# A change to a kernel

A Trainium2 kernel in Tile. Each change is traced through the code before it is run; then its result is given, and at the end why.

## The inputs

From the reference program:

~~~python
D_MODEL = 1024
BATCH = 1
SEQ = 256
DEPTH = 1
HEAD_DIM = 64
RWKV_HEADS = 8
RWKV_WIDTH = RWKV_HEADS * HEAD_DIM
ATT_HEADS = 8
ATT_WIDTH = ATT_HEADS * HEAD_DIM
IDX_HEADS = 8
IDX_DIM = 64
DECAY_RANK = 64
AAA_RANK = 64
GATE_RANK = 128
MAX_TOPK = 256
Q_BLOCK = 128
ROPE_THETA = 10000.0
D_FF = ((8 * D_MODEL // 3 + 255) // 256) * 256
NORM_EPS = 1e-6
LNX_EPS = 64e-5
RWKV_COLS = 3 * RWKV_WIDTH + DECAY_RANK + AAA_RANK + GATE_RANK
ATT_COLS = 3 * ATT_WIDTH
IDX_COLS = IDX_HEADS * IDX_DIM + IDX_DIM + IDX_HEADS
GATE_COLS = 2 * D_MODEL
IN_COLS = RWKV_COLS + ATT_COLS + IDX_COLS + GATE_COLS
GDN_HEADS = 8
GDN_DK = 128
GDN_DV = 128
GDN_CONV = 4
GDN_CHUNK = 64
DIL_PATTERN = ((128, 1), (512, 4), (2048, 16))
DIL_HEADS_PER_GROUP = 4
DIL_HD = 128
DIL_BLOCK = 128
N_EXPERTS = 64
TOP_K = 8
N_GROUPS = 8
TOPK_GROUPS = 4
D_EXPERT = 256
D_SHARED = 256
ROUTE_SCALE = 2.5
MOE_TOKEN_BLOCK = 512
EPS = 1e-6
GDN_QK_W = GDN_HEADS * GDN_DK
GDN_V_W = GDN_HEADS * GDN_DV
def setup_inputs(seed=0):
    out = dict(first_inputs(seed))
    for name, value in second_inputs(seed + 1).items():
        if name != "x":
            out[name + "_2"] = value
    return out
def setup_inputs(seed=0):
    import zlib
    import numpy as np
    out = dict(_drawn_inputs(seed))
    spreads = {}
    factors = {'k_k': 4.288,
     'lnx_b': 3.96,
     'g_mix_2': 2.706,
     'gdn_norm_g_2': 3.918,
     'dil_q_norm_g_2': 5.75,
     'dil_k_norm_g_2': 4.901}
    for name, (base, spread) in spreads.items():
        noise = np.random.default_rng([zlib.crc32(name.encode()), seed]).standard_normal(out[name].shape)
        drawn = base * np.exp(spread * noise) if base else spread * noise
        out[name] = __import__('jax').numpy.asarray(drawn.astype(out[name].dtype))
    for name, factor in factors.items():
        out[name] = (out[name] * factor).astype(out[name].dtype)
    return out
~~~

## The kernel

This version passes the check below. Parts that the changes do not touch are left out, as marked.

~~~python
from contextlib import ExitStack
import numpy as np
import concourse.bass as bass
import concourse.tile as tile
from concourse import mybir
F32 = mybir.dt.float32
F32R = mybir.dt.float32r
AF = mybir.ActivationFunctionType
ALU = mybir.AluOpType
AX = mybir.AxisListType
PSUM = bass.MemoryType.PSUM
D = 1024
S = 256
NB = D // 128
NEG = -1.0e30
MARK = -3.3e38
NW = 3
NR2 = 20
NSTAT = 4
NA = 12
KAPPA = float(np.exp(-0.5))
class Cols:
    def __init__(self):
        self.parts, self.at, self.n = [], {}, 0
    def add(self, name, a):
        a = np.asarray(a)
        if a.shape[0] < 128:
            a = np.concatenate([a, np.zeros((128 - a.shape[0],) + a.shape[1:], a.dtype)], 0)
        a = a.reshape(128, -1)
        self.at[name] = (self.n, a.shape[1])
        self.parts.append(a)
        self.n += a.shape[1]
    def array(self):
        return np.ascontiguousarray(np.concatenate(self.parts, 1))
def constants():
# ... lines 36 to 41 left out
    lev = []
# ... lines 43 to 46 left out
    c.add("cos", np.tile(np.cos(ang), (4, 1)).astype(f))
    c.add("sin", np.tile(np.concatenate([-np.sin(ang), np.sin(ang)], 0), (2, 1)).astype(f))
# ... lines 49 to 87 left out
    m.add("ltie", np.tile((np.arange(64)[None, :] < np.arange(64)[:, None]).astype(f), (2, 1)))
    m.add("iota", np.tile(np.arange(128, dtype=f), (128, 1)))
    add = np.zeros(64, f)
    add[:NSTAT] = 1.0e6 * (NSTAT - np.arange(NSTAT))
    m.add("keyrow", np.tile(add, (128, 1)))
    m.add("keycol", np.tile(add, 2)[:, None])
    m.add("ecol", np.where(p < 64, p, 0).astype(f)[:, None])
    m.add("cap", np.tile(np.where(np.arange(64) < NA, 128, 64).astype(f), (128, 1)))
    return c0, c, d, m
def fcols(v):
    v = np.asarray(v)
    return np.ascontiguousarray(v.reshape(-1, 128).T)
def wgroups(w, cols):
    k, n = w.shape
    return np.ascontiguousarray(
        w.reshape(k // 128, 128, n // cols, cols).transpose(2, 1, 0, 3).reshape(n // cols, 128, -1))
def lay_out(inp):
    A = {}
    P = Cols()
    x = np.asarray(inp["x"]).reshape(S, D)
    A["xT"] = np.ascontiguousarray(x.T.reshape(NB, 128, S).transpose(1, 0, 2).reshape(128, -1))
    w_in = np.asarray(inp["w_in"])
    rw, at, ix = 1792, 1792 + 1536, 1792 + 1536 + 584
    A["w_in"] = wgroups(np.concatenate([w_in[:, :at + 512], w_in[:, ix:]], 1), 256)
# ... lines 112 to 151 left out
    return A, P.at, cat
def body(tc, A, pat, cat, taps=None, upto=99):
    with ExitStack() as es:
        _body(es, tc, A, pat, cat, taps or {}, upto)
def _body(es, tc, A, pat, cat, taps, upto):
    nc = tc.nc
    pool = lambda name, bufs=1: es.enter_context(tc.tile_pool(name=name, bufs=bufs))
    cp = pool("const")
    wp = pool("wts")
    ap_ = pool("act")
    ps = es.enter_context(tc.tile_pool(name="ps", bufs=1, space=PSUM))
    xT = ap_.tile([128, NB, S], F32, name="hT", tag="s0", bufs=1)
    nc.sync.dma_start(out=xT.rearrange("p a b -> p (a b)"), in_=A["xT"])
    par = cp.tile(list(A["params"].shape), F32, name="par")
    nc.scalar.dma_start(out=par, in_=A["params"])
    cst = {}
    def load_consts(pool_, i):
        cst[i] = pool_.tile(list(A["consts%d" % i].shape), F32, name="cst%d" % i)
        nc.scalar.dma_start(out=cst[i], in_=A["consts%d" % i])
    load_consts(cp, 0)
    ones = cp.tile([128, 128], F32, name="ones")
    nc.vector.memset(ones, 1.0)
    def pcol(name, j=0, n=1):
        o = pat[name][0] + j
        return par[:, o:o + n]
    def cc(name, rows=128):
        i, o, n = cat[name]
        return cst[i][0:rows, o:o + n]
    ident = cc("ident")
    epsd = cp.tile([128, 4], F32, name="epsd")
    for i, v in enumerate((1e-6, 64e-5)):
        nc.vector.memset(epsd[:, i:i + 1], v)
    def tap(name, t):
        if name in taps:
            nc.sync.dma_start(out=taps[name], in_=t)
    def pt(tag, name, bufs):
        return ps.tile([128, 512], F32, name=name, tag=tag, bufs=bufs)
    def wload(src):
        n = src.shape[-1]
        t = wp.tile([128, 2048], F32, name="w", tag="w", bufs=NW)
        nc.sync.dma_start(out=t[:, :n], in_=src)
        return t[:, :n]
    def wsplit(w):
        out = []
        for o in range(0, w.shape[-1], 1024):
            x = w[:, o:min(o + 1024, w.shape[-1])]
            n = x.shape[-1]
            hi = wp.tile([128, 1024], F32R, name="wh", tag="wh", bufs=3)
            lo = wp.tile([128, 1024], F32R, name="wl", tag="wl", bufs=3)
            nc.scalar.copy(hi[:, :n], x)
            nc.vector.tensor_sub(lo[:, :n], x, hi[:, :n].bitcast(F32))
            out.append((hi[:, :n], lo[:, :n]))
        return out
    def wblocks(src, cols):
        for hi, lo in wsplit(wload(src)):
            for o in range(0, hi.shape[-1], cols):
                yield hi[:, o:o + cols], lo[:, o:o + cols]
    def mm3(out, lhs, rhs, first, last):
        (lh, ll), (rh, rl) = lhs, rhs
        kw = dict(skip_group_check=True)
        nc.tensor.matmul(out, lh, rh, start=first, stop=False, **kw)
        nc.tensor.matmul(out, lh, rl, start=False, stop=False, **kw)
        nc.tensor.matmul(out, ll, rh, start=False, stop=last, **kw)
    def dense_pair(src, u, nk=NB, m=256):
        p = pt("d", "dps", 4)
        for k, (wh, wl) in enumerate(wblocks(src, m)):
            for i in range((m + 127) // 128):
                c = slice(128 * i, min(m, 128 * (i + 1)))
                mm3(p[0:c.stop - c.start, 256 * i:256 * (i + 1)], (wh[:, c], wl[:, c]), (u[0][:, k, :], u[1][:, k, :]),
                    k == 0 and i == 0, k == nk - 1)
        return p
    def split_act(src, nblk, name, bufs=1):
        hi = ap_.tile([128, nblk, S], F32R, name=name + "h", tag=name + "h", bufs=bufs)
        lo = ap_.tile([128, nblk, S], F32R, name=name + "l", tag=name + "l", bufs=bufs)
        for b in range(nblk):
            nc.scalar.copy(hi[:, b, :], src[:, b, :])
            nc.vector.tensor_sub(lo[:, b, :], src[:, b, :], hi[:, b, :].bitcast(F32))
        return hi, lo
    def rms_scaled(h, gcol, out):
        sq = ap_.tile([128, NB, S], F32, name="sq", tag="s1", bufs=1)
        p = pt("d", "nps", 4)
        for b in range(NB):
            nc.scalar.activation(sq[:, b, :], h[:, b, :], AF.Square)
            nc.tensor.matmul(p[:, 0:S], ones, sq[:, b, :], start=b == 0, stop=b == NB - 1)
        sd = ap_.tile([128, S], F32, name="sd", tag="sd", bufs=1)
        nc.scalar.activation(sd, p[:, 0:S], AF.Sqrt, scale=1.0 / D, bias=epsd[:, 0:1])
        rs = ap_.tile([128, S], F32, name="rs", tag="rs", bufs=1)
        nc.vector.reciprocal(rs, sd)
        for b in range(NB):
            nc.vector.scalar_tensor_tensor(out[:, b, :], h[:, b, :], gcol(b), rs, op0=ALU.mult, op1=ALU.mult)
    def rms(h, gname, out):
        rms_scaled(h, lambda b: pcol(gname, b), out)
    u = ap_.tile([128, NB, S], F32, name="u", tag="s1", bufs=1)
    rms(xT, "norm1_g", u)
    uu = split_act(u, NB, "u")
    mx = es.enter_context(ExitStack())
    rp = mx.enter_context(tc.tile_pool(name="rwkv", bufs=1))
    load_consts(rp, 1)
    halves = (slice(0, 64), slice(64, 128))
    fl = lambda t: t.rearrange("p a b -> p (a b)")
    ck = lambda t: t.rearrange("p j (c t) -> p j c t", t=64)
    hc = lambda h: slice(64 * h, 64 * (h + 1))
    r2 = lambda name: rp.tile([128, 2, S], F32, name=name, tag="r2", bufs=NR2)
    r128 = lambda name: r2(name).rearrange("p a (b x) -> p (a b) x", x=128)
    omm = rp.tile([128, 14], F32, name="omm")
    nc.vector.tensor_scalar(omm, pcol("tshift_mu", 0, 14), -1.0, 1.0, op0=ALU.mult, op1=ALU.add)
    oka = rp.tile([128, 4], F32, name="oka")
    nc.vector.tensor_scalar(oka, pcol("k_a", 0, 4), -1.0, 1.0, op0=ALU.mult, op1=ALU.add)
    low = [fl(r2("low%d" % i)) for i in range(2)]
    for i in range(2):
        nc.scalar.dma_start(out=low[i], in_=A["lowrank"][:, 512 * i:512 * (i + 1)])
    def shift_group(g, dst):
        p = dense_pair(A["w_in"][g], uu)
        for i in range(2):
            j = 2 * g + i
            q = p[:, 256 * i:256 * (i + 1)]
            d = dst[:, i, :]
            nc.scalar.activation(d, q, AF.Copy, scale=omm[:, j:j + 1])
            nc.vector.scalar_tensor_tensor(d[:, 1:], q[:, 0:S - 1], pcol("tshift_mu", j), d[:, 1:],
                                           op0=ALU.mult, op1=ALU.add)
    def solve(ring, lev, NT, X, XT, nu, want):
        idb = ident.unsqueeze(1).to_broadcast([128, nu, 128])
        for li in range(6):
            last = li == 5
            nm = ring("nm").rearrange("p a (b c d) -> p (a b) c d", c=2, d=64)
            lm = cc(lev)[:, 128 * li:128 * (li + 1)].rearrange("p (a b) -> p a b", a=2)
            nc.gpsimd.tensor_tensor(nm, NT.unsqueeze(2).to_broadcast([128, nu, 2, 64]),
                                    lm.unsqueeze(1).to_broadcast([128, nu, 2, 64]), op=ALU.mult)
            nm = nm.rearrange("p u a b -> p u (a b)")
            def prod(lhs, rhs):
                p = pt("c", "sps", 4)
                for q in range(nu):
                    nc.tensor.matmul(p[:, 128 * q:128 * (q + 1)], lhs[:, q, :], rhs(q), start=True, stop=True)
                return p[:, 0:128 * nu].rearrange("p (u x) -> p u x", x=128)
            if li == 0:
                p = prod(nm, lambda q: ident)
                nc.vector.tensor_tensor(X, p, idb, op=ALU.add)
                nc.vector.tensor_tensor(XT, nm, idb, op=ALU.add)
                continue
            p = prod(nm, lambda q: X[:, q, :])
            T1 = ring("T1").rearrange("p a (b x) -> p (a b) x", x=128)
            nc.scalar.copy(T1, p)
            pX = prod(XT, lambda q: T1[:, q, :]) if not last or want == "X" else None
            pT = prod(T1, lambda q: XT[:, q, :]) if not last or want == "XT" else None
            if pX is not None:
                nc.vector.tensor_tensor(X, X, pX, op=ALU.add)
            if pT is not None:
                nc.vector.tensor_tensor(XT, XT, pT, op=ALU.add)
    lor0 = r2("lor0")
    shift_group(6, lor0)
    lor = rp.tile([128, 2, S], F32, name="lor")
    sgd = rp.tile([128, S], F32, name="sgd")
# ... lines 304 to 308 left out
    def rwkv(g, yT):
# ... lines 310 to 327 left out
        nc.scalar.activation(fl(Pv), fl(cpv), AF.Exp, scale=-KAPPA)
        nc.scalar.activation(fl(iP), fl(cum), AF.Exp, scale=KAPPA)
        nc.scalar.activation(fl(PP), fl(cum), AF.Exp, scale=-KAPPA)
        PC = rp.tile([128, 2, 4], F32, name="PC", tag="PC", bufs=2)
        nc.scalar.copy(PC, ck(PP)[:, :, :, 63])
        kk = r2("kk")
        kn = rp.tile([128, S], F32, name="kn", tag="t1", bufs=4)
        nc.gpsimd.memset(kn, 0.0)
        p = pt("c", "kps", 4)
        for j in range(2):
            nc.scalar.activation(kk[:, j, :], k[:, j, :], AF.Copy, scale=pcol("k_k", 2 * g + j))
            ksq = rp.tile([128, S], F32, name="ksq", tag="t1", bufs=4)
# ... lines 340 to 354 left out
        for j in range(2):
            rk = rp.tile([128, S], F32, name="rk", tag="t1", bufs=4)
# ... lines 357 to 360 left out
        zr = rp.tile([128, 2, 4, 2, 2, 64], F32, name="zr", tag="zr", bufs=1)
        nc.gpsimd.memset(zr[0:64, :, :, 1].rearrange("p a c b t -> p (a c) (b t)"), 0.0)
        nc.gpsimd.memset(zr[64:128, :, :, 0].rearrange("p a c b t -> p (a c) (b t)"), 0.0)
        for i, hf in enumerate(halves):
            for j in range(2):
                nc.vector.scalar_tensor_tensor(zr[hf, j, :, i, 0, :], ck(kk)[hf, j], -1.0, ck(Pv)[hf, j],
                                               op0=ALU.mult, op1=ALU.mult)
                nc.vector.tensor_tensor(zr[hf, j, :, i, 1, :], ck(r)[hf, j], ck(PP)[hf, j], op=ALU.mult)
        bh, kh = aa, km
        nc.vector.tensor_mul(fl(bh), fl(kk), fl(aa))
        nc.vector.tensor_mul(fl(bh), fl(bh), fl(iP))
        nc.vector.tensor_mul(fl(kh), fl(km), fl(iP))
        bp, kp = r2("bp"), r2("kp")
        for j in range(2):
            pc = PC[:, j, :].unsqueeze(2).to_broadcast([128, 4, 64])
            nc.gpsimd.tensor_tensor(ck(bp)[:, j], ck(bh)[:, j], pc, op=ALU.mult)
            nc.gpsimd.tensor_tensor(ck(kp)[:, j], ck(kh)[:, j], pc, op=ALU.mult)
        VT = rp.tile([128, 2, 2, 256], F32, name="VT", tag="VT", bufs=1)
        for i, hf in enumerate(halves):
            nc.gpsimd.memset(VT[hf, :, 1 - i, :], 0.0)
        BT, KT = r2("BT"), r2("KT")
        for n in range(2):
            tk = slice(128 * n, 128 * (n + 1))
            for src, dst in ((v, VT), (bp, BT), (kp, KT)):
                p = pt("c", "tps", 4)
                for j in range(2):
                    nc.tensor.transpose(p[:, 128 * j:128 * (j + 1)], src[:, j, tk], ident)
                if dst is VT:
                    for i, hf in enumerate(halves):
                        nc.scalar.copy(VT[hf, n, i, :], p[hf, 0:256])
                else:
                    nc.scalar.copy(dst[:, n], p[:, 0:256])
        MB = rp.tile([128, 2, 4, 2, 64], F32, name="MB", tag="MB", bufs=1)
        MK = rp.tile([128, 2, 4, 2, 64], F32, name="MK", tag="MK", bufs=1)
        rwm = cc("rwm").unsqueeze(1).to_broadcast([128, 4, 128])
        XT = rp.tile([128, 2, 4, 128], F32, name="XT", tag="XT", bufs=1)
        for n in range(2):
            for src, dst in ((bh, MB), (kh, MK)):
                p = pt("c", "mps", 4)
                for j in range(2):
                    for i, hf in enumerate(halves):
                        c = 2 * n + i
                        nc.tensor.matmul(p[hf, 256 * j:256 * (j + 1)], src[:, j, 64 * c:64 * (c + 1)],
                                         zr[:, j, c].rearrange("p a b t -> p (a b t)"), start=True, stop=True)
                nc.vector.tensor_tensor(dst[:, n].rearrange("p u a b -> p u (a b)"),
                                        p.rearrange("p (u x) -> p u x", x=128), rwm, op=ALU.mult)
            X = r128("X")
            solve(r2, "levt", MB[:, n, :, 0, :], X, XT[:, n], 4, "XT")
        Y, SAz = r2("Y"), r2("SAz")
        Wt = rp.tile([128, 256], F32, name="Wt", tag="t1", bufs=4)
        nc.gpsimd.memset(Wt, 0.0)
        nc.gpsimd.memset(SAz, 0.0)
        ST = None
        for c in range(4):
# ... lines 415 to 417 left out
            for h in range(4):
                nc.tensor.matmul(p[hf, hc(h)], MK[:, n, h, 0, :], VT[:, n, i, hc(h)], start=True, stop=c == 0)
                if c:
                    nc.tensor.matmul(p[hf, hc(h)], zr[:, h // 2, c, h % 2, 0, :], ST[:, h // 2, :], start=False, stop=True)
# ... lines 422 to 426 left out
            SN = None
            if c < 3:
# ... lines 429 to 435 left out
                SN = rp.tile([128, 2, 64], F32, name="SN", tag="SN", bufs=3)
# ... lines 437 to 448 left out
            ST = SN
        for n in range(2):
            y3 = Y[:, n].rearrange("p (h x) -> p h x", x=64)
            mv = rp.tile([128, 2, 4], F32, name="mv", tag="mv", bufs=2)
# ... lines 453 to 456 left out
            ysq = rp.tile([128, 256], F32, name="ysq", tag="t1", bufs=4)
# ... lines 458 to 465 left out
            for j in range(2):
                nc.vector.tensor_scalar(yT[:, j, 128 * n:128 * (n + 1)], p[:, 128 * j:128 * (j + 1)],
                                        pcol("lnx_g", 2 * g + j), pcol("lnx_b", 2 * g + j), op0=ALU.mult, op1=ALU.add)
        nc.vector.tensor_add(fl(yT), fl(yT), fl(bon))
        nc.vector.tensor_mul(fl(yT), fl(yT), fl(gg))
    yA = ap_.tile([128, 2, 4, S], F32R, name="yA", tag="s0", bufs=1)
    for g in range(2):
        y = r2("yT")
        rwkv(g, y)
        nc.scalar.copy(yA[:, 0, 2 * g:2 * g + 2], y)
        nc.vector.tensor_tensor(yA[:, 1, 2 * g:2 * g + 2], y, yA[:, 0, 2 * g:2 * g + 2].bitcast(F32), op=ALU.subtract)
        if "ya" in taps:
            nc.sync.dma_start(out=taps["ya"][:, 512 * g:512 * (g + 1)], in_=fl(y))
    if upto == 1:
        return
    dp = mx.enter_context(tc.tile_pool(name="dsa", bufs=1))
    def rope(p, outs):
        x = r2("rx")
        nc.scalar.copy(fl(x), p)
        y = r2("ry")
        for a in range(4):
            b = a ^ 1
            nc.gpsimd.dma_start(out=y[32 * a:32 * a + 32], in_=x[32 * b:32 * b + 32])
        cb = cc("cos").unsqueeze(1).to_broadcast([128, 2, S])
        sb = cc("sin").unsqueeze(1).to_broadcast([128, 2, S])
        nc.vector.tensor_tensor(x, x, cb, op=ALU.mult)
        nc.gpsimd.tensor_tensor(y, y, sb, op=ALU.mult)
        for rows, o in outs:
            nc.vector.tensor_tensor(o, x[rows], y[rows], op=ALU.add)
    every = slice(0, 128)
    kz = dp.tile([128, 4, 2, S], F32, name="kz", tag="kz")
    qq = dp.tile([128, 2, 4, S], F32, name="qq", tag="qq")
    qT, qi = qq[:, 0], qq[:, 1]
    vt = dp.tile([128, 2, 512], F32, name="vt")
    ki = dp.tile([128, 2, S], F32, name="ki")
    wi = dp.tile([128, 2, 8], F32, name="wi")
    for i, hf in enumerate(halves):
        nc.gpsimd.memset(kz[hf, :, 1 - i, :], 0.0)
        nc.gpsimd.memset(ki[hf, 1 - i, :], 0.0)
    p = dense_pair(A["w_ix"], uu, m=72)
    xi, xj = r2("xi"), r2("xj")
    nc.gpsimd.memset(xi[64:128, 0, :], 0.0)
    nc.scalar.copy(xi[0:72, 0, :], p[0:72, 0:S])
    for a in range(2):
        nc.gpsimd.dma_start(out=xj[32 * a:32 * a + 32, 0, :], in_=xi[32 * (a ^ 1):32 * (a ^ 1) + 32, 0, :])
    for n in range(2):
        p = pt("c", "wps", 4)
        nc.tensor.matmul(p[:, 0:8], xi[:, 0, 128 * n:128 * (n + 1)], cc("widx"), start=True, stop=True)
        nc.scalar.activation(wi[:, n, :], p[:, 0:8], AF.Copy, scale=float(64 ** -0.5 * 8 ** -0.5))
    nc.vector.tensor_tensor(xi[0:64, 1, :], xi[0:64, 0, :], cc("cos", 64), op=ALU.mult)
    nc.vector.tensor_tensor(xj[0:64, 1, :], xj[0:64, 0, :], cc("sin", 64), op=ALU.mult)
    nc.vector.tensor_tensor(ki[0:64, 0, :], xi[0:64, 1, :], xj[0:64, 1, :], op=ALU.add)
    nc.gpsimd.dma_start(out=ki[64:128, 1, :], in_=ki[0:64, 0, :])
    for i in range(2):
        rope(dense_pair(A["w_in"][13 + i], uu), [(every, qi[:, 2 * i:2 * i + 2])])
    for i in range(2):
        rope(dense_pair(A["w_in"][7 + i], uu), [(every, qT[:, 2 * i:2 * i + 2])])
    for i in range(2):
        rope(dense_pair(A["w_in"][9 + i], uu), [(hf, kz[hf, 2 * i:2 * i + 2, a, :]) for a, hf in enumerate(halves)])
    for i in range(2):
        p = pt("d", "vps", 4)
        for k, (wh, wl) in enumerate(wblocks(A["w_in"][11 + i], 256)):
            for n in range(2):
                tk = slice(128 * n, 128 * (n + 1))
                mm3(p[:, 256 * n:256 * (n + 1)], (uu[0][:, k, tk], uu[1][:, k, tk]), (wh, wl), k == 0 and n == 0, k == NB - 1)
        nc.scalar.copy(vt[:, :, 256 * i:256 * (i + 1)], p.rearrange("p (n c) -> p n c", n=2))
    gates = (ap_.tile([128, NB, S], F32, name="ga", tag="s1", bufs=1), dp.tile([128, NB, S], F32, name="gb"))
    for i in range(8):
        g = i % 4
        nc.scalar.activation(fl(gates[i // 4][:, 2 * g:2 * g + 2]), dense_pair(A["w_in"][15 + i], uu), AF.Sigmoid)
    yB = dp.tile([128, 2, 4, S], F32R, name="yB")
    def attend(n):
        tk = slice(128 * n, 128 * (n + 1))
        nk = 128 * (n + 1)
        sc = dp.tile([128, S], F32, name="sc", tag="sc", bufs=2)
        for j in range(4):
            p = pt("c", "ips", 4)
            p3 = p[:, 0:2 * nk].rearrange("p (a k) -> p a k", a=2)
            nc.tensor.matmul(p3, qi[:, j, tk], ki[:, :, 0:nk], start=True, stop=True)
            rl = r2("rl")
            nc.scalar.activation(rl[:, :, 0:nk], p3, AF.Relu)
            for a in range(2):
                h = 2 * j + a
                in1 = sc[:, 0:nk] if h else cc("caus%d" % n)
                nc.vector.scalar_tensor_tensor(sc[:, 0:nk], rl[:, a, 0:nk], wi[:, n, h:h + 1], in1, op0=ALU.mult, op1=ALU.add)
        for _ in range(8):
            m8 = dp.tile([128, 8], F32, name="m8", tag="m8", bufs=2)
            nc.vector.max(m8, sc[:, 0:nk])
            nc.vector.match_replace(sc[:, 0:nk], m8, sc[:, 0:nk], MARK)
        bias = dp.tile([128, S], F32, name="bias", tag="bias", bufs=2)
        nc.vector.tensor_scalar(bias[:, 0:nk], sc[:, 0:nk], -3.0e38, NEG, op0=ALU.is_gt, op1=ALU.mult)
        nc.vector.tensor_tensor(bias[:, 0:nk], bias[:, 0:nk], cc("caus%d" % n), op=ALU.add)
        pv = pt("c", "ops", 4)
        for j in range(4):
            p = pt("c", "qps", 4)
            p3 = p[:, 0:2 * nk].rearrange("p (a k) -> p a k", a=2)
            nc.tensor.matmul(p3, qT[:, j, tk], kz[:, j, :, 0:nk], start=True, stop=True)
            x = r2("lx")
            st = dp.tile([128, 2, 2], F32, name="st", tag="st", bufs=3)
            nc.vector.scalar_tensor_tensor(x[:, :, 0:nk], p3, 0.125, bias[:, 0:nk].unsqueeze(1).to_broadcast([128, 2, nk]),
                                           op0=ALU.mult, op1=ALU.add)
            nc.vector.reduce_max(st[:, 0, :], x[:, :, 0:nk], axis=AX.X)
            nc.vector.tensor_scalar(st[:, 0, :], st[:, 0, :], -1.0, None, op0=ALU.mult)
            for a in range(2):
                nc.scalar.activation(x[:, a, 0:nk], x[:, a, 0:nk], AF.Exp, bias=st[:, 0, a:a + 1], accum_out=st[:, 1, a:a + 1])
            nc.vector.reciprocal(st[:, 1, :], st[:, 1, :])
            for a in range(2):
                nc.gpsimd.tensor_scalar(x[:, a, 0:nk], x[:, a, 0:nk], st[:, 1, a:a + 1], None, op0=ALU.mult)
            p = pt("c", "xps", 4)
            for a in range(2):
                for b in range(n + 1):
                    nc.tensor.transpose(p[:, 128 * (a * (n + 1) + b):128 * (a * (n + 1) + b + 1)],
                                        x[:, a, 128 * b:128 * (b + 1)], ident)
            xt = fl(r2("xt"))
            nc.scalar.copy(xt[:, 0:2 * nk], p[:, 0:2 * nk])
            for b in range(n + 1):
                for a, hf in enumerate(halves):
                    o = 128 * (a * (n + 1) + b)
                    nc.tensor.matmul(pv[hf, 128 * j:128 * (j + 1)], vt[:, b, hc(2 * j + a)], xt[:, o:o + 128],
                                     start=b == 0, stop=b == n)
        pv3 = pv.rearrange("p (j t) -> p j t", j=4)
        nc.scalar.copy(yB[:, 0, :, tk], pv3)
        nc.vector.tensor_tensor(yB[:, 1, :, tk], pv3, yB[:, 0, :, tk].bitcast(F32), op=ALU.subtract)
    for n in range(2):
        attend(n)
    if "yb" in taps:
        t = ap_.tile([128, 4, S], F32, name="tapt")
        nc.vector.tensor_tensor(fl(t), fl(yB[:, 0]).bitcast(F32), fl(yB[:, 1]).bitcast(F32), op=ALU.add)
        tap("yb", fl(t))
    if upto == 2:
        return
    mg = tuple(ap_.tile([128, NB, S], F32R, name="mg" + x, tag="u" + x, bufs=1) for x in "hl")
    def merge(r2, mg, g, ga, gb, wa, wb, ya, yb, nka, nkb):
        t = []
        for sg, w, y, nk in ((ga, wa, ya, nka), (gb, wb, yb, nkb)):
            m = fl(r2("mrg"))
            nc.vector.tensor_tensor(m, sg, dense_pair(w, y, nk), op=ALU.mult)
            t.append(m)
        nc.gpsimd.tensor_tensor(t[0], t[0], t[1], op=ALU.add)
        o = slice(2 * g, 2 * g + 2)
        nc.scalar.copy(fl(mg[0][:, o]), t[0])
        nc.vector.tensor_sub(fl(mg[1][:, o]), t[0], fl(mg[0][:, o]).bitcast(F32))
    for g in range(4):
        o = slice(2 * g, 2 * g + 2)
        merge(r2, mg, g, fl(gates[0][:, o]), fl(gates[1][:, o]), A["wo_r"][g], A["wo_a"][g],
              (yA[:, 0], yA[:, 1]), (yB[:, 0], yB[:, 1]), 4, 4)
    xT = ap_.tile([128, NB, S], F32, name="hT1", tag="s0", bufs=1)
    for g in range(4):
        t = r2("xres")
        nc.scalar.dma_start(out=fl(t), in_=A["xT"][:, 512 * g:512 * (g + 1)])
        p = dense_pair(A["w_out"][g], mg)
        nc.vector.tensor_tensor(fl(xT[:, 2 * g:2 * g + 2]), p, fl(t), op=ALU.add)
    mx.close()
    tap("h1", fl(xT))
    if upto == 3:
        return
    fx = es.enter_context(ExitStack())
    fp = fx.enter_context(tc.tile_pool(name="ffn", bufs=2))
    def norm_split(gname):
        u = ap_.tile([128, NB, S], F32, name="u", tag="s1", bufs=1)
        rms(xT, gname, u)
        return split_act(u, NB, "u")
    def gated(fp, pg, pu, hi, lo):
        t = fp.tile([128, 512], F32, name="silu", tag="silu")
        nc.scalar.activation(t, pg, AF.Silu)
        nc.vector.tensor_tensor(t, t, pu, op=ALU.mult)
        nc.scalar.copy(hi, t)
        nc.vector.tensor_sub(lo, t, hi.bitcast(F32))
    def accumulate(acc, src, act, first, last):
        for k, (wh, wl) in enumerate(wblocks(src, 1024)):
            for ct in range(NB):
                c = slice(128 * ct, 128 * (ct + 1))
                o = 256 * (ct % 2)
                mm3(acc[ct // 2][:, o:o + 256], (wh[:, c], wl[:, c]), (act[0][:, k, :], act[1][:, k, :]),
                    first and k == 0 and ct % 2 == 0, last and k == 1)
    md = ap_.tile([128, 48], F32, name="md")
    ct = fp.tile([128, 8], F32, name="ct", bufs=1)
    nc.scalar.dma_start(out=ct, in_=A["cT"])
    nc.scalar.activation(ct, ct, AF.Silu)
    ada = fp.tile([128, 3, 2048], F32, name="ada", bufs=1)
    def ada_step(i):
# ... lines 647 to 657 left out
        row = fp.tile([128, 512], F32, name="row")
# ... lines 659 to 665 left out
    uu = norm_split("norm2_g")
    acc = [pt("c", "acc%d" % i, 4) for i in range(4)]
    for g in range(11):
        pg = dense_pair(A["ffn_in"][g], uu)
        pu = dense_pair(A["ffn_in"][11 + g], uu)
        act = (fp.tile([128, 2, S], F32R, name="acth"), fp.tile([128, 2, S], F32R, name="actl"))
# ... lines 672 to 683 left out
    bp = bx.enter_context(tc.tile_pool(name="b2", bufs=1))
    load_consts(bp, 2)
    def rms_mod(gname, o_sc, o_sh, hi, lo, keep=False):
        cf = ap_.tile([128, 8], F32, name="cf", tag="cf", bufs=2)
        nc.vector.scalar_tensor_tensor(cf, md[:, o_sc:o_sc + 8], 1.0, pcol(gname, 0, 8), op0=ALU.add, op1=ALU.mult)
        t = ap_.tile([128, NB, S], F32, name="u", tag="s1", bufs=1)
# ... lines 690 to 700 left out
    uu = tuple(ap_.tile([128, NB, S], F32R, name="u" + x, tag="u" + x, bufs=1) for x in "hl")
    rms_mod("g_mix_2", 8, 0, *uu)
    q2 = lambda name: bp.tile([128, 2, S], F32, name=name, tag="q2", bufs=14)
    q128 = lambda name: q2(name).rearrange("p a (b x) -> p (a b) x", x=128)
    ba = bp.tile([128, S], F32, name="ba")
# ... lines 706 to 708 left out
    gt = lambda name: bp.tile([128, 2, 8], F32, name=name)
    beta, gl, sp, sx, gc, egc, nbe, kds = [gt(n) for n in "beta gl sp sx gc egc nbe kds".split()]
    etot = bp.tile([128, 2, 2, 8], F32, name="etot")
    nal = bp.tile([128, 8], F32, name="nal")
# ... lines 713 to 738 left out
    def conv_silu(g, dst):
        p = dense_pair(A["w_in_2"][g], uu)
        for i in range(2):
            x = p[:, 256 * i:256 * (i + 1)]
            d = dst[:, i, :]
            tapc = lambda j: pcol("conv", 4 * (2 * g + i) + j)
            nc.scalar.activation(d, x, AF.Copy, scale=tapc(3))
            for sh in (1, 2, 3):
                nc.vector.scalar_tensor_tensor(d[:, sh:], x[:, 0:S - sh], tapc(3 - sh), d[:, sh:], op0=ALU.mult, op1=ALU.add)
        nc.scalar.activation(dst, dst, AF.Silu)
    def bcast_row(rows, r):
        p = pt("c", "rps", 4)
        nc.tensor.matmul(p[:, 0:S], ident[:, r:r + 1].to_broadcast([128, 128]), rows, start=True, stop=True)
        return p[:, 0:S]
    yA2 = bp.tile([128, 2, 8, S], F32R, name="yA2")
    def gdn(hp):
        qk = bp.tile([128, 2, 2, S], F32, name="qk", tag="qk", bufs=2)
# ... lines 756 to 761 left out
        rn = bp.tile([128, S], F32, name="rn", tag="rn", bufs=2)
# ... lines 763 to 792 left out
        N, QD = u64(q2("N")), u64(q2("QD"))
        p = pt("c", "kkp", 4)
        for n in range(2):
            for a in range(2):
                for i, hf in enumerate(halves):
                    ch = slice(64 * (2 * n + i), 64 * (2 * n + i + 1))
                    nc.tensor.matmul(p[hf, 128 * (2 * n + a):128 * (2 * n + a + 1)], qk[:, 1, a, ch], qk[:, :, a, ch], start=True, stop=True)
        p3 = p.rearrange("p (u b x) -> p u b x", u=4, b=2)
# ... lines 801 to 804 left out
        X, XT = q128("X"), q128("XT")
        solve(q2, "levn", N, X, XT, 4, "X")
# ... lines 807 to 814 left out
        VN = q2("VN")
        nc.gpsimd.memset(VN, 0.0)
        R = q2("R")
# ... lines 818 to 820 left out
        for c in range(4):
# ... lines 822 to 840 left out
            if c < 3:
# ... lines 842 to 844 left out
                SN = bp.tile([128, 256], F32, name="SN", tag="SN2", bufs=4)
# ... lines 846 to 860 left out
        ms = bp.tile([128, 4], F32, name="ms", tag="ms", bufs=2)
# ... lines 862 to 880 left out
    yB2 = bp.tile([128, 2, 4, S], F32R, name="yB2")
    gqk = bp.tile([128, 1], F32, name="gqk")
    nc.vector.tensor_tensor(gqk, pcol("dil_q_norm_g_2"), pcol("dil_k_norm_g_2"), op=ALU.mult)
    def dilated(sp_):
        qkd = bp.tile([128, 12, S], F32, name="qkd", tag="qkd", bufs=1)
        qd, kd = qkd[:, 0:6], qkd[:, 6:12]
        vd = bp.tile([128, 2, 6, 128], F32, name="vd", tag="vd", bufs=1)
        rn = bp.tile([128, S], F32, name="rnd", tag="rn", bufs=2)
# ... lines 889 to 906 left out
        rq = bp.tile([128, 2, 16], F32, name="rq", tag="rq", bufs=2)
# ... lines 908 to 918 left out
        pv = pt("c", "pvd", 4)
        for n in range(2):
# ... lines 921 to 923 left out
            for a in range(2):
                x = bp.tile([128, 3, S], F32, name="xd", tag="xd", bufs=2)
                st = bp.tile([128, 2], F32, name="std", tag="std", bufs=3)
# ... lines 927 to 954 left out
    if "yb2" in taps:
        t = ap_.tile([128, 4, S], F32, name="tapt")
# ... lines 957 to 960 left out
    mg = (bp.tile([128, NB, S], F32R, name="mgh2", tag="qkd", bufs=1),
          ap_.tile([128, NB, S], F32R, name="mgl2", tag="s1", bufs=1))
# ... lines 963 to 979 left out
    mp = ex.enter_context(tc.tile_pool(name="moe", bufs=1))
    load_consts(mp, 3)
    wr = mp.tile([128, 8, 64], F32, name="wr")
    nc.scalar.dma_start(out=fl(wr), in_=A["w_rt"])
    uu = tuple(ap_.tile([128, NB, S], F32R, name="u" + x, tag="u" + x, bufs=1) for x in "hl")
# ... lines 985 to 988 left out
    lgt = mp.tile([128, S], F32, name="lgt")
# ... lines 990 to 994 left out
    s64 = lambda name: mp.tile([128, 2, 64], F32, name=name)
# ... lines 996 to 998 left out
    gs = mp.tile([128, 2, 8], F32, name="gs")
    g8 = mp.tile([128, 16, 8], F32, name="g8")
# ... lines 1001 to 1004 left out
    t8 = mp.tile([128, 2, 8], F32, name="t8")
# ... lines 1006 to 1016 left out
    pc = mp.tile([128, 2, 128], F32, name="pc")
    den = mp.tile([128, 2], F32, name="den")
# ... lines 1019 to 1029 left out
    mdup = mp.tile([128, 2, 2, 64], F32, name="mdup")
# ... lines 1031 to 1036 left out
    cnt = mp.tile([128, 2], F32, name="cnt")
    nc.scalar.copy(cnt[:, 0:1], p[:, 192:193])
    nc.vector.tensor_tensor(cnt[:, 1:2], cnt[:, 0:1], cc("keycol"), op=ALU.add)
    key = mp.tile([128, 64], F32, name="key")
    nc.vector.tensor_tensor(key, p[:, 128:192], cc("keyrow"), op=ALU.add)
    gtk = mp.tile([128, 64], F32, name="gtk")
    nc.vector.scalar_tensor_tensor(gtk, key, cnt[:, 1:2], cc("ltie"), op0=ALU.is_equal, op1=ALU.mult)
    nc.vector.scalar_tensor_tensor(gtk, key, cnt[:, 1:2], gtk, op0=ALU.is_gt, op1=ALU.add)
    rank = mp.tile([128, 1], F32, name="rank")
    nc.vector.reduce_sum(rank, gtk, axis=AX.X)
    pi = mp.tile([128, 2, 64], F32, name="pi")
# ... lines 1048 to 1052 left out
    idx = mp.tile([1, 128], mybir.dt.int32, name="idx")
    nc.vector.memset(idx, 0)
    nc.vector.tensor_copy(idx[:, 0:64], p[0:1, 0:64])
    ovf = mp.tile([1, 64], F32, name="ovf")
    nc.vector.tensor_tensor(ovf, p[0:1, 64:128], cc("cap", 1), op=ALU.is_gt)
    trip = mp.tile([1, 2], F32, name="trip")
# ... lines 1059 to 1062 left out
    tripi = mp.tile([1, 2], mybir.dt.int32, name="tripi")
# ... lines 1064 to 1067 left out
    pct = mp.tile([128, S], F32, name="pct")
# ... lines 1069 to 1072 left out
    pcp = mp.tile([128, 2, 128], F32, name="pcp")
    nc.scalar.copy(pcp, p[:, 0:256].rearrange("p (n x) -> p n x", n=2))
    cwr = mp.tile([128, 2, 128], F32, name="cwr")
# ... lines 1076 to 1079 left out
    ht = [mp.tile([128, 2, D], F32R, name="ht%d" % i) for i in range(2)]
# ... lines 1081 to 1089 left out
    act = (mp.tile([128, 2, S], F32R, name="acth"), mp.tile([128, 2, S], F32R, name="actl"))
# ... lines 1091 to 1093 left out
    def eload(q):
# ... lines 1095 to 1098 left out
        for j in range(3):
            if nload[0] % 2:
                w = wp.tile([128, 2048], F32, name="w", tag="w", bufs=NW)
            else:
                w = mp.tile([128, 2048], F32, name="mw", tag="mw", bufs=4)
# ... lines 1104 to 1114 left out
    def group(qs):
        P = mp.tile([128, 2, 256], F32R, name="P", tag="P", bufs=2)
# ... lines 1117 to 1122 left out
        xg = mp.tile([128, NB, 256], F32, name="xg", tag="xg", bufs=2)
# ... lines 1124 to 1132 left out
        for i, q in enumerate(qs):
            m = 128 // len(q)
            sl = [slice(m * a, m * (a + 1)) for a in range(len(q))]
            W = [eload(e) for e in q]
# ... lines 1137 to 1147 left out
            cs = mp.tile([128, 1], F32, name="cs", tag="cs", bufs=3)
# ... lines 1149 to 1151 left out
            PT = mp.tile([128, 256], F32R, name="PT", tag="PT", bufs=2)
            nc.scalar.copy(PT, px[:, 0:256])
            sg = mp.tile([128, 256], F32, name="sgx", tag="sgx", bufs=2)
# ... lines 1155 to 1159 left out
            hT = mp.tile([128, 2, 128], F32, name="hT2", tag="hT2", bufs=2)
            nc.scalar.copy(fl(hT), ph[:, 0:256])
            yh = mp.tile([128, D], F32R, name="yh", tag="yh", bufs=2)
            yl = mp.tile([128, D], F32R, name="yl", tag="yl", bufs=2)
# ... lines 1164 to 1188 left out
    with tc.For_i(0, trips, 1) as it:
        q = it + base
        v = nc.sync.value_load(idx[0:1, bass.ds(q, 1)], min_val=0, max_val=63)
        W = [mp.tile([128, 2048], F32, name="mw", tag="mw", bufs=4) for j in range(3)]
        for j in range(3):
            nc.sync.dma_start(out=W[j], in_=A["w_exp"][bass.ds(v, 1), j].rearrange("a p c -> p (a c)"))
        cw = mp.tile([128, 2, 1], F32, name="cwc")
# ... lines 1196 to 1199 left out
        cwb = mp.tile([128, S], F32, name="cwb")
        nc.scalar.copy(cwb, p[:, 0:S])
        hf32 = mp.tile([128, 2, S], F32, name="hf32")
# ... lines 1203 to 1217 left out
def kernel(**inputs):
    import concourse.bacc as _bacc
    from concourse.bass_utils import run_bass_kernel_spmd as _run
    A, pat, cat = lay_out({n: np.asarray(a) for n, a in inputs.items()})
    nc = _bacc.Bacc("TRN2", target_bir_lowering=False, num_devices=1, dynamic_dma_scratch_size=2048)
    aps, arrays = {}, {}
    for n, a in A.items():
        arrays[f"in_{n}_dram"] = np.ascontiguousarray(a)
        aps[n] = nc.dram_tensor(f"in_{n}_dram", a.shape, mybir.dt.from_np(a.dtype), kind="ExternalInput").ap()
    aps["out"] = nc.dram_tensor("out_0_dram", (128, NB * S), F32, kind="ExternalOutput").ap()
# ... lines 1228 to 1233 left out
~~~

## The check

Each version is built for the chip and then run in the instruction-level simulator with its race detector on. The run must end, and the outputs must be finite and agree with the reference within bounds. A version can fail by a data race, a semaphore race, a deadlock, NaN or inf, wrong values, a read of memory that it has not written, or a refusal by the build. The simulator fills memory that was never written with NaN and refuses most reads of bytes that still belong to an earlier tile. Tile gives a tile its slot at its first write; tiles of one tag take their slots in the order in which the code first writes them, while other ready work may be reordered; a deadlock over slots is found when the kernel is built.

## Change 1, to the kernel above

~~~diff
--- before.py
+++ after.py
@@ -15,7 +15,7 @@
 NEG = -1.0e30
 MARK = -3.3e38
 NW = 3
-NR2 = 20
+NR2 = 16
 NSTAT = 4
 NA = 12
 KAPPA = float(np.exp(-0.5))
@@ -358,7 +358,7 @@
             p = pt("c", "bps", 4)
             nc.tensor.matmul(p[:, 0:S], cc("blk64"), rk, start=True, stop=True)
             nc.vector.tensor_tensor(bon[:, j, :], v[:, j, :], p[:, 0:S], op=ALU.mult)
-        zr = rp.tile([128, 2, 4, 2, 2, 64], F32, name="zr", tag="zr", bufs=1)
+        zr = rp.tile([128, 2, 4, 2, 2, 64], F32, name="zr", tag="zr", bufs=2)
         nc.gpsimd.memset(zr[0:64, :, :, 1].rearrange("p a c b t -> p (a c) (b t)"), 0.0)
         nc.gpsimd.memset(zr[64:128, :, :, 0].rearrange("p a c b t -> p (a c) (b t)"), 0.0)
         for i, hf in enumerate(halves):
@@ -375,7 +375,7 @@
             pc = PC[:, j, :].unsqueeze(2).to_broadcast([128, 4, 64])
             nc.gpsimd.tensor_tensor(ck(bp)[:, j], ck(bh)[:, j], pc, op=ALU.mult)
             nc.gpsimd.tensor_tensor(ck(kp)[:, j], ck(kh)[:, j], pc, op=ALU.mult)
-        VT = rp.tile([128, 2, 2, 256], F32, name="VT", tag="VT", bufs=1)
+        VT = rp.tile([128, 2, 2, 256], F32, name="VT", tag="VT", bufs=2)
         for i, hf in enumerate(halves):
             nc.gpsimd.memset(VT[hf, :, 1 - i, :], 0.0)
         BT, KT = r2("BT"), r2("KT")
@@ -390,10 +390,10 @@
                         nc.scalar.copy(VT[hf, n, i, :], p[hf, 0:256])
                 else:
                     nc.scalar.copy(dst[:, n], p[:, 0:256])
-        MB = rp.tile([128, 2, 4, 2, 64], F32, name="MB", tag="MB", bufs=1)
-        MK = rp.tile([128, 2, 4, 2, 64], F32, name="MK", tag="MK", bufs=1)
+        MB = rp.tile([128, 2, 4, 2, 64], F32, name="MB", tag="MB", bufs=2)
+        MK = rp.tile([128, 2, 4, 2, 64], F32, name="MK", tag="MK", bufs=2)
         rwm = cc("rwm").unsqueeze(1).to_broadcast([128, 4, 128])
-        XT = rp.tile([128, 2, 4, 128], F32, name="XT", tag="XT", bufs=1)
+        XT = rp.tile([128, 2, 4, 128], F32, name="XT", tag="XT", bufs=2)
         for n in range(2):
             for src, dst in ((bh, MB), (kh, MK)):
                 p = pt("c", "mps", 4)
@@ -468,24 +468,22 @@
                                         pcol("lnx_g", 2 * g + j), pcol("lnx_b", 2 * g + j), op0=ALU.mult, op1=ALU.add)
         nc.vector.tensor_add(fl(yT), fl(yT), fl(bon))
         nc.vector.tensor_mul(fl(yT), fl(yT), fl(gg))
-    yA = ap_.tile([128, 2, 4, S], F32R, name="yA", tag="s0", bufs=1)
-    for g in range(2):
-        y = r2("yT")
-        rwkv(g, y)
-        nc.scalar.copy(yA[:, 0, 2 * g:2 * g + 2], y)
-        nc.vector.tensor_tensor(yA[:, 1, 2 * g:2 * g + 2], y, yA[:, 0, 2 * g:2 * g + 2].bitcast(F32), op=ALU.subtract)
-        if "ya" in taps:
-            nc.sync.dma_start(out=taps["ya"][:, 512 * g:512 * (g + 1)], in_=fl(y))
-    if upto == 1:
-        return
+    yAB = ap_.tile([128, 2, 4, S], F32, name="yAB", tag="s0", bufs=1)
+    yA, yB = yAB[:, 0], yAB[:, 1]
+    yAB = ap_.tile([128, 2, 4, S], F32, name="yAB", tag="s0", bufs=1)
+    yA, yB = yAB[:, 0], yAB[:, 1]
+    def rwkv_out(g):
+        rwkv(g, yA[:, 2 * g:2 * g + 2])
+    rwkv_out(0)
     dp = mx.enter_context(tc.tile_pool(name="dsa", bufs=1))
+    d2 = lambda name: dp.tile([128, 2, S], F32, name=name, tag="d2", bufs=6)
     def rope(p, outs):
-        x = r2("rx")
+        x = d2("rx")
         nc.scalar.copy(fl(x), p)
-        y = r2("ry")
+        y = d2("ry")
         for a in range(4):
             b = a ^ 1
-            nc.gpsimd.dma_start(out=y[32 * a:32 * a + 32], in_=x[32 * b:32 * b + 32])
+            nc.sync.dma_start(out=y[32 * a:32 * a + 32], in_=x[32 * b:32 * b + 32])
         cb = cc("cos").unsqueeze(1).to_broadcast([128, 2, S])
         sb = cc("sin").unsqueeze(1).to_broadcast([128, 2, S])
         nc.vector.tensor_tensor(x, x, cb, op=ALU.mult)
@@ -503,11 +501,11 @@
         nc.gpsimd.memset(kz[hf, :, 1 - i, :], 0.0)
         nc.gpsimd.memset(ki[hf, 1 - i, :], 0.0)
     p = dense_pair(A["w_ix"], uu, m=72)
-    xi, xj = r2("xi"), r2("xj")
+    xi, xj = d2("xi"), d2("xj")
     nc.gpsimd.memset(xi[64:128, 0, :], 0.0)
     nc.scalar.copy(xi[0:72, 0, :], p[0:72, 0:S])
     for a in range(2):
-        nc.gpsimd.dma_start(out=xj[32 * a:32 * a + 32, 0, :], in_=xi[32 * (a ^ 1):32 * (a ^ 1) + 32, 0, :])
+        nc.sync.dma_start(out=xj[32 * a:32 * a + 32, 0, :], in_=xi[32 * (a ^ 1):32 * (a ^ 1) + 32, 0, :])
     for n in range(2):
         p = pt("c", "wps", 4)
         nc.tensor.matmul(p[:, 0:8], xi[:, 0, 128 * n:128 * (n + 1)], cc("widx"), start=True, stop=True)
@@ -515,7 +513,7 @@
     nc.vector.tensor_tensor(xi[0:64, 1, :], xi[0:64, 0, :], cc("cos", 64), op=ALU.mult)
     nc.vector.tensor_tensor(xj[0:64, 1, :], xj[0:64, 0, :], cc("sin", 64), op=ALU.mult)
     nc.vector.tensor_tensor(ki[0:64, 0, :], xi[0:64, 1, :], xj[0:64, 1, :], op=ALU.add)
-    nc.gpsimd.dma_start(out=ki[64:128, 1, :], in_=ki[0:64, 0, :])
+    nc.sync.dma_start(out=ki[64:128, 1, :], in_=ki[0:64, 0, :])
     for i in range(2):
         rope(dense_pair(A["w_in"][13 + i], uu), [(every, qi[:, 2 * i:2 * i + 2])])
     for i in range(2):
@@ -529,11 +527,6 @@
                 tk = slice(128 * n, 128 * (n + 1))
                 mm3(p[:, 256 * n:256 * (n + 1)], (uu[0][:, k, tk], uu[1][:, k, tk]), (wh, wl), k == 0 and n == 0, k == NB - 1)
         nc.scalar.copy(vt[:, :, 256 * i:256 * (i + 1)], p.rearrange("p (n c) -> p n c", n=2))
-    gates = (ap_.tile([128, NB, S], F32, name="ga", tag="s1", bufs=1), dp.tile([128, NB, S], F32, name="gb"))
-    for i in range(8):
-        g = i % 4
-        nc.scalar.activation(fl(gates[i // 4][:, 2 * g:2 * g + 2]), dense_pair(A["w_in"][15 + i], uu), AF.Sigmoid)
-    yB = dp.tile([128, 2, 4, S], F32R, name="yB")
     def attend(n):
         tk = slice(128 * n, 128 * (n + 1))
         nk = 128 * (n + 1)
@@ -542,7 +535,7 @@
             p = pt("c", "ips", 4)
             p3 = p[:, 0:2 * nk].rearrange("p (a k) -> p a k", a=2)
             nc.tensor.matmul(p3, qi[:, j, tk], ki[:, :, 0:nk], start=True, stop=True)
-            rl = r2("rl")
+            rl = d2("rl")
             nc.scalar.activation(rl[:, :, 0:nk], p3, AF.Relu)
             for a in range(2):
                 h = 2 * j + a
@@ -560,7 +553,7 @@
             p = pt("c", "qps", 4)
             p3 = p[:, 0:2 * nk].rearrange("p (a k) -> p a k", a=2)
             nc.tensor.matmul(p3, qT[:, j, tk], kz[:, j, :, 0:nk], start=True, stop=True)
-            x = r2("lx")
+            x = d2("lx")
             st = dp.tile([128, 2, 2], F32, name="st", tag="st", bufs=3)
             nc.vector.scalar_tensor_tensor(x[:, :, 0:nk], p3, 0.125, bias[:, 0:nk].unsqueeze(1).to_broadcast([128, 2, nk]),
                                            op0=ALU.mult, op1=ALU.add)
@@ -576,22 +569,22 @@
                 for b in range(n + 1):
                     nc.tensor.transpose(p[:, 128 * (a * (n + 1) + b):128 * (a * (n + 1) + b + 1)],
                                         x[:, a, 128 * b:128 * (b + 1)], ident)
-            xt = fl(r2("xt"))
+            xt = fl(d2("xt"))
             nc.scalar.copy(xt[:, 0:2 * nk], p[:, 0:2 * nk])
             for b in range(n + 1):
                 for a, hf in enumerate(halves):
                     o = 128 * (a * (n + 1) + b)
                     nc.tensor.matmul(pv[hf, 128 * j:128 * (j + 1)], vt[:, b, hc(2 * j + a)], xt[:, o:o + 128],
                                      start=b == 0, stop=b == n)
-        pv3 = pv.rearrange("p (j t) -> p j t", j=4)
-        nc.scalar.copy(yB[:, 0, :, tk], pv3)
-        nc.vector.tensor_tensor(yB[:, 1, :, tk], pv3, yB[:, 0, :, tk].bitcast(F32), op=ALU.subtract)
+        nc.scalar.copy(yB[:, :, tk], pv.rearrange("p (j t) -> p j t", j=4))
     for n in range(2):
         attend(n)
-    if "yb" in taps:
-        t = ap_.tile([128, 4, S], F32, name="tapt")
-        nc.vector.tensor_tensor(fl(t), fl(yB[:, 0]).bitcast(F32), fl(yB[:, 1]).bitcast(F32), op=ALU.add)
-        tap("yb", fl(t))
+    gates = (ap_.tile([128, NB, S], F32, name="ga", tag="s1", bufs=1), rp.tile([128, NB, S], F32, name="gb", tag="zr", bufs=2))
+    for i in range(8):
+        g = i % 4
+        nc.scalar.activation(fl(gates[i // 4][:, 2 * g:2 * g + 2]), dense_pair(A["w_in"][15 + i], uu), AF.Sigmoid)
+    tap("ya", fl(yA))
+    tap("yb", fl(yB))
     if upto == 2:
         return
     mg = tuple(ap_.tile([128, NB, S], F32R, name="mg" + x, tag="u" + x, bufs=1) for x in "hl")
@@ -605,10 +598,18 @@
         o = slice(2 * g, 2 * g + 2)
         nc.scalar.copy(fl(mg[0][:, o]), t[0])
         nc.vector.tensor_sub(fl(mg[1][:, o]), t[0], fl(mg[0][:, o]).bitcast(F32))
+    ysp = []
+    for y, tag in ((yA, "zr"), (yB, "kz")):
+        t = (dp if tag == "kz" else rp).tile([128, 2, 4, S], F32R, name="ysp", tag=tag, bufs=1 if tag == "kz" else 2)
+        for j in range(2):
+            o = slice(2 * j, 2 * j + 2)
+            nc.scalar.copy(t[:, 0, o], y[:, o])
+            nc.vector.tensor_tensor(t[:, 1, o], y[:, o], t[:, 0, o].bitcast(F32), op=ALU.subtract)
+        ysp.append((t[:, 0], t[:, 1]))
     for g in range(4):
         o = slice(2 * g, 2 * g + 2)
         merge(r2, mg, g, fl(gates[0][:, o]), fl(gates[1][:, o]), A["wo_r"][g], A["wo_a"][g],
-              (yA[:, 0], yA[:, 1]), (yB[:, 0], yB[:, 1]), 4, 4)
+              ysp[0], ysp[1], 4, 4)
     xT = ap_.tile([128, NB, S], F32, name="hT1", tag="s0", bufs=1)
     for g in range(4):
         t = r2("xres")
~~~

### Trace

1. Hunks in order.
 - `NR2 = 20` becomes 16: tag "r2" in pool `rp`, 2 KiB a slot.
 - `zr`, `VT`, `MB`, `MK`, `XT` go from `bufs=1` to `bufs=2` in `rp`.
 - The block with `yA` (F32R, hi and lo) and `for g in range(2)` around `rwkv(g, y)` is removed. In its place stand two copies of `yAB = ap_.tile([128, 2, 4, S], F32, ... tag="s0")` with `yA, yB = yAB[:, 0], yAB[:, 1]`, a function `rwkv_out(g)`, and one call, `rwkv_out(0)`.
 - A ring `d2` (6 slots of 2 KiB, pool `dp`) replaces `r2` for `rx`, `ry`, `xi`, `xj`, `rl`, `lx`, `xt`.
 - Rope and `xj`/`ki` copies move from `nc.gpsimd.dma_start` to `nc.sync.dma_start`.
 - The gates move to after `attend`; `gb` takes tag "zr" in `rp`; the `dp` tile `yB` is gone.
 - `attend` ends with one copy into `yB[:, :, tk]`.
 - Taps become plain calls.
 - A new loop builds `ysp` from `yA` and `yB`, in tags "zr" and "kz"; `merge` now takes `ysp[0]` and `ysp[1]`.

2. `NR2 = 16`. Can the ring starve inside `rwkv`? Tiles that live long: `low[0]`, `low[1]`, then `r`, `k`, `v`, the `Pv`/`iP`/`PP`/`cum`/`cpv` family, `kk`, `aa`, `km`, `bon`, `gg`. That is 15 names if each is an r2 tile of its own. Which of them share a slot is decided in lines 310 to 327 and 340 to 354, which are left out. From `bp, kp` on, the visible set shrinks: `r`, `Pv`, `PP` are last read at `zr`, and after the transposes `v`, `bp`, `kp` end too, leaving `gg`, `bon`, `bh`, `kh`, `BT`, `KT` plus `X`, `nm`, `T1`, about 9. The old `yT` slot no longer comes from this ring. The printed lines show no starvation; the earlier part stays unseen.

3. Space. `rp`: r2 loses 8 KiB. `zr` has 2048 fp32 elements, 8 KiB more; `VT`, `MB`, `MK`, `XT` have 1024 each, 4 KiB more apiece. Net +16 KiB. `dp`: `gb` (8) and `yB` (8) leave, `d2` (12) comes, net -4 KiB. Overall +12 KiB. The total cannot be formed: the widths of `params` and of the constant arrays come from left-out lines, and the usable limit under `dynamic_dma_scratch_size=2048` is not printed. A rough sum of the visible tiles is 48 (wts) + 34 (act) + 87 (rwkv) + 38 (dsa) = 207 KiB before constants. This remains a risk that the page cannot settle.

4. The doubled `yAB`. Does the first copy hold the single s0 slot against the second? A slot is given at first write. The first `yAB` loses both its names at the second assignment, and nothing writes it. Only the second takes the slot, after `hT` is released; `hT` is last read in `rms(xT, "norm1_g", u)`. Harmless duplication.

5. Who writes `yA`? Before, the loop ran `rwkv(0, y)` and `rwkv(1, y)`, and each trip filled `yA[:, 0, 2g:2g+2]` and `yA[:, 1, 2g:2g+2]`. Now `rwkv_out(g)` runs `rwkv(g, yA[:, 2 * g:2 * g + 2])`, where the first writers are `nc.vector.tensor_scalar(yT[:, j, 128 * n:128 * (n + 1)], ...)` for j in 0, 1 and n in 0, 1. With g = 0 that covers blocks 0 and 1 of `yA`, all 256 columns. With g = 1 it would cover blocks 2 and 3. Is there a call with g = 1? The only call in the diff is `rwkv_out(0)`. Going through the later text as changed: after the `dsa` pool come `rope`, the index block, the ropes, the `vt` loop, `attend`, the gates, the taps, `merge`, the `ysp` loop. Each of these is printed in full, and none calls `rwkv_out(1)`. Nor does another line there write `yA`.

6. Who reads `yA`? The `ysp` loop, first trip `y = yA`, tag "zr". j = 0: `nc.scalar.copy(t[:, 0, o], y[:, o])` with o = 0:2, written in step 5. j = 1: o = 2:4, so the ScalarE copy reads `yA[:, 2:4, :]`, 2 KiB per partition, bytes 2048 to 4095 of `yAB`. No instruction has written those bytes under the name `yAB`. The slot earlier held `hT`: `xT` of 8 * 256 * 4 = 8 KiB, the same size, loaded by DMA. So the bytes still hold the input activations' blocks 2 and 3 and belong to the earlier tile. The simulator refuses such a read. The same gap meets `tensor_tensor(t[:, 1, o], y[:, o], ...)` next. No condition guards the loop, so it is met on every schedule.

7. `yB`: `nc.scalar.copy(yB[:, :, tk], pv...)` for n = 0 and 1 writes 4 blocks by 128 columns twice, which is all of bytes 4096 to 8191. The read of `yB` is covered.

8. `gb` and `ysp` in tag "zr", two slots: `zr` of group 0 first, then `gb`, then `ysp`. The third needs `zr`'s slot back, and `zr` is last read in the chunk loop of `rwkv(0)`. `gb` is read only later in `merge` and keeps its own slot. `ysp` for `yB` in "kz" waits for the last `qps` matmul of `attend(1)`. No cycle. `ga` in "s1" follows `u`, last read by `split_act`.

9. Ring `d2`: rope holds `rx`, `ry`; the index block `xi`, `xj`; `attend` `rl`, `lx`, `xt`. Six slots suffice, since each is consumed before later ones are required.

10. DMAs on sync. A rope copy waits for `nc.scalar.copy(fl(x), p)`, whose weights were loaded by earlier `wload` calls on the same queue. Loads behind it belong to later blocks, so nothing it waits for sits behind it. SP issues plain DMAs by HWDGE, as the Trainium skill's "DMA: Bandwidth & Descriptors" states, and these copies have no cast and no transpose. Tile supplies the waits.

11. `merge`: `ysp[0]` is `(t[:, 0], t[:, 1])`, F32R, indexed `u[0][:, k, :]` for k in 0 to 3, so blocks 2 and 3 would feed `wo_r` too. The matmul dtypes agree.

12. Weighing. Certain on every schedule: the second RWKV group is never computed, and the `ysp` loop at j = 1 reads half of `yA` that no one wrote, in a slot last owned by `hT`. Possible and earlier, at build time: the extra 12 KiB, and the 16-slot ring with its unseen demand. Neither of those is shown by printed lines. The forecast is a refused read at the first `ysp` copy with o = 2:4.

Verdict before the run: it reads memory that it has not written, or goes out of bounds (chance of passing: 3 in 100).

### Result

The version read memory that it had not written, or went out of bounds.

~~~text
RuntimeError: Attempt to read data for sbuf tensor yAB_212 (id: 30) accessed memory that's potentially conflicting with
  - hT_67 (line 163, 
~~~

## Trying a fix

Steps 5 and 6 found this fault. The message names `yAB_212` (id: 30), read where `hT_67`, the tile of line 163, still conflicts; it is cut after that line number. A repair must supply the missing group 1 call, placed beside `rwkv_out(0)` to keep the old group order.

~~~diff
--- before.py
+++ after.py
@@ -476,4 +476,5 @@
         rwkv(g, yA[:, 2 * g:2 * g + 2])
     rwkv_out(0)
+    rwkv_out(1)
     dp = mx.enter_context(tc.tile_pool(name="dsa", bufs=1))
     d2 = lambda name: dp.tile([128, 2, S], F32, name=name, tag="d2", bufs=6)
~~~

With g = 1 the `yT` writers fill blocks 2 and 3 of `yA`, so every byte that the `ysp` loop reads has a writer. Tag "zr" then sees two `zr` tiles, `gb` and `ysp`, each after an earlier one ends. The call adds no pool space. The remaining risks are the 16 slots of "r2" across two groups, partly in left-out lines, and wrong values hidden until now. The old order of the groups makes both small. Chance of passing: 88 in 100.

The patched version passed the check.

The run confirms that the call with g = 1 gives blocks 2 and 3 of `yA` their writer, and that 16 "r2" slots and the pools suffice for both groups; the patched version was not run on a chip. The patch cures the fault and gives up no line of the change. Of the four tiles in tag "zr", the two `zr` tiles take its two free slots; only `gb` and `ysp` wait for an earlier tile to end. By the code, the call could also stand later, before the gates (not run). No run tested the other hunks alone.

## Why change 1 failed

The rule is the check's own: the simulator refuses most reads of bytes that still belong to an earlier tile, this one among them. Before the change, `for g in range(2)` wrote both halves of `yA`, which protected its readers. By the code a chip would be harmed too: the heads of the second group are never computed, and `hT`'s old activations would be multiplied by `wo_r` (not run).

The trace in hindsight. The forecast was right. Steps 5 and 6 decided it, and their finding holds. One sentence of step 6, "No condition guards the loop", is too strong: `if upto == 2: return` stands before the loop, but the default `upto=99` passes it. Recounted: `zr` 8 KiB, four tiles at 4 KiB each, r2 minus 8, net +16 in `rp`; `dp` minus 16 plus 12; +12 overall. Steps 2 and 3 rested on left-out lines; the failing version built, and the patched version passed with both groups, so neither space nor the 16-slot ring stood in the way. The patched version keeps the doubled `yAB`, which agrees with step 4's finding that it is harmless.

To carry over. When a loop over groups is turned into a helper function, count the calls against the old trip count and compare the slices they write with the slices later code reads, above all where the tile reuses an older tile's slot.
